# A change to a kernel

A Trainium2 kernel in Tile. Each change is traced through the code before it is run; then its result is given, and at the end why.

## The inputs

From the reference program:

~~~python
D_MODEL = 1024
BATCH = 1
SEQ = 256
DEPTH = 2
DEC_BATCH = 8
DEC_SEQ = 8
PAST_LEN = 2048
PAGE_SIZE = 128
N_MIXERS = 2
N_LRU = (DEPTH + 1) // 2
N_RWKV = DEPTH // 2
D_RNN = D_MODEL
LRU_BLOCKS = 4
LRU_BLOCK_W = D_RNN // LRU_BLOCKS
CONV_W = 4
RG_C = 8.0
HEAD_SIZE = 64
RWKV_HEADS = D_MODEL // HEAD_SIZE
D_DECAY_LORA = 64
D_AAA_LORA = 64
D_MV_LORA = 32
D_GATE_LORA = 160
D_FF = 2816
FFN_RES = 0.5
N_MOD = 9
NORM_EPS = 1e-6
GN_EPS = HEAD_SIZE * 1e-5
kernel_name = 'hybrid_rglru_rwkv7_adaln_macaron_step'
~~~

## The kernel

This version passes the check below. Parts that the changes do not touch are left out, as marked.

~~~python
from contextlib import ExitStack
import numpy as np
import concourse.bass as bass
import concourse.tile as tile
from concourse import mybir
from concourse._compat import with_exitstack
F32 = mybir.dt.float32
F32R = mybir.dt.float32r
AF = mybir.ActivationFunctionType
ALU = mybir.AluOpType
PSUM = bass.MemoryType.PSUM
DRAM = bass.MemoryType.DRAM
D = 1024
NT = D // 128
TP, NB, TS = 256, 8, 8
T = TP + NB * TS
# ... lines 17 to 23 left out
DECAY = float(np.exp(-0.5))
# ... lines 25 to 73 left out
def trunk_kernel(ctx: ExitStack, tc: tile.TileContext, I: dict, O: dict, upto=99):
    nc = tc.nc
    const = ctx.enter_context(tc.tile_pool(name="const", bufs=1))
    big = ctx.enter_context(tc.tile_pool(name="big", bufs=1))
# ... lines 78 to 80 left out
    X = [big.tile([128, NT, T], F32, tag="x", name="x")]
# ... lines 82 to 86 left out
    eye = const.tile([128, 128], F32, name="eye")
# ... lines 88 to 93 left out
    def v(name, i):
        return vec[:, V[name], i:i + 1]
    def s3(ap):
        return ap.rearrange("p (b t) -> p b t", t=TS)
# ... lines 98 to 108 left out
    class Ada:
# ... lines 110 to 121 left out
        def finish(self):
# ... lines 123 to 129 left out
            dst = mod[:, m:m + 2].rearrange("p m (h c) b -> p (m h) c b", h=2)
            bias = adab[:, m:m + 2].rearrange("p m (h c u) -> p (m h) c u", h=2, u=1)
# ... lines 132 to 141 left out
    class Norm:
# ... lines 143 to 151 left out
        def scale(self, i):
# ... lines 153 to 169 left out
        def tile(self, i):
            if self.sc is not None:
                if i == 0:
                    self.shift_cols()
                self.scale(i)
            self.stats(i)
        def finish(self, psum, tag="ada"):
# ... lines 177 to 188 left out
    st = {}
    def item(blocks, fn):
        items.append((blocks, fn))
    def ada_items(p, halves=(0, 1)):
        out = []
        for k in range(NT):
            for h in halves:
                def fn(w, k=k, h=h):
                    if (k, h) == (0, halves[0]):
                        st["ada", p] = Ada(p, halves, stat, st["psum"])
                    st["ada", p].step(w[0], k, h)
                out.append(([(I["ada_w"][p, k, h], False, 1024)], fn))
        out.append(([], None))
        out.append(([], lambda w: st["ada", p].finish()))
        return out
# ... lines 204 to 211 left out
            ps = st["psum"] = es.enter_context(tc.tile_pool(name=f"ffps{l}{s}", bufs=1, space=PSUM))
# ... lines 213 to 265 left out
    def lru_items(nxt):
        out = []
        L = {}
        def seg(t):
            return t[:, 0:TP + 3], t[:, TP + 3:CW].rearrange("p (b t) -> p b t", t=TS + 3)
        def start(w):
            es = L["es"] = ExitStack()
            P = L["p"] = es.enter_context(tc.tile_pool(name="lru", bufs=1))
            L["t"] = es.enter_context(tc.tile_pool(name="lrut", bufs=2))
            st["psum"] = es.enter_context(tc.tile_pool(name="lrups", bufs=1, space=PSUM))
# ... lines 276 to 282 left out
                L[n] = P.tile([128, NT, T], dt, name="L" + n)
            st["norm"].finish(st["psum"])
        out.append(([], start))
        def rec(w, i):
# ... lines 287 to 302 left out
            for o, src, w_ in ((xc[:, 0:TP], p_, TP), (s3(xc[:, TP:T]), s_, TS)):
                sl = (lambda j: src[:, j:j + TP]) if w_ == TP else (lambda j: src[:, :, j:j + TS])
                nc.vector.tensor_scalar(o, sl(0), v("cw0", i), v("conv_b", i), op0=ALU.mult, op1=ALU.add)
                for j in (1, 2, 3):
                    nc.vector.scalar_tensor_tensor(out=o, in0=sl(j), scalar=v(f"cw{j}", i), in1=o, op0=ALU.mult, op1=ALU.add)
            nc.scalar.copy(out=L["xch"][:, i], in_=xc)
            nc.vector.tensor_tensor(out=L["xcl"][:, i], in0=xc, in1=L["xch"].bitcast(F32)[:, i], op=ALU.subtract)
            if i == NT - 1:
                nc.scalar.dma_start(out=O["conv"], in_=L["nconv"])
        for i in range(NT):
            out.append(([(I["lru_in"][NT + i], True, 1024)], lambda w, i=i: rec(w, i)))
        def gates(w, n):
            psum, tmp = st["psum"], L["t"]
            wh, wl = w[0]
            for s in range(2):
                i = 2 * n + s
                for g, dst, b in ((0, "r", "gb_r"), (1, "a", "gb_i")):
# ... lines 320 to 327 left out
                    nc.scalar.activation(out=L[dst][:, i], in_=ps[:, :T], func=AF.Sigmoid, bias=v(b, i))
                nc.vector.tensor_tensor(out=L["xc"][:, i], in0=L["xc"][:, i], in1=L["a"][:, i], op=ALU.mult)
        def recur(w, n):
# ... lines 331 to 333 left out
            for i in ii:
                a, r = L["a"][:, i], L["r"][:, i]
                nc.scalar.activation(out=a, in_=r, func=AF.Exp, scale=cls[:, i:i + 1])
                th[i] = tmp.tile([128, T], F32, tag="th", name="th")
                nc.scalar.activation(out=th[i], in_=r, func=AF.Tanh, scale=ncls[:, i:i + 1])
                sq = tmp.tile([128, T], F32, tag="sqa", name="sqa")
                nc.scalar.activation(out=sq, in_=a, func=AF.Square)
                nc.vector.scalar_tensor_tensor(out=th[i], in0=sq, scalar=1.0, in1=th[i], op0=ALU.add, op1=ALU.mult)
            for i in ii:
                nc.scalar.activation(out=th[i], in_=th[i], func=AF.Sqrt)
            for i in ii:
                a, u = L["a"][:, i], L["xc"][:, i]
                nc.vector.tensor_tensor(out=u, in0=u, in1=th[i], op=ALU.mult)
                a0, u0 = s3(a[:, TP:T])[:, :, 0], s3(u[:, TP:T])[:, :, 0]
                t = tmp.tile([128, NB], F32, tag="ah", name="ah")
                nc.vector.tensor_tensor(out=t, in0=a0, in1=L["h0"][:, i], op=ALU.mult)
                nc.vector.tensor_tensor(out=u0, in0=u0, in1=t, op=ALU.add)
                nc.vector.memset(a0, 0.0)
                hs = L["r"][:, i]
                nc.vector.tensor_tensor_scan(hs, a, u, 0.0, op0=ALU.mult, op1=ALU.add)
                nc.gpsimd.tensor_copy(out=L["nh"][:, i, 0:1], in_=hs[:, TP - 1:TP])
                nc.gpsimd.tensor_copy(out=L["nh"][:, i, 1:9], in_=s3(hs[:, TP:T])[:, :, TS - 1])
            if n == 3:
                nc.scalar.dma_start(out=O["lru_h"], in_=L["nh"])
        def gate(w, i):
# ... lines 359 to 362 left out
            nc.scalar.copy(out=sr, in_=ps[:, T:NC])
            g = L["gb"][:, i]
            nc.vector.tensor_tensor(out=g, in0=ps[:, :T], in1=rstd, op=ALU.mult)
            nc.vector.tensor_tensor(out=s3(g[:, TP:T]), in0=s3(g[:, TP:T]), in1=bc(sr[:, 1:9]), op=ALU.add)
            nc.vector.tensor_scalar(g[:, 0:TP], g[:, 0:TP], sr[:, 0:1], None, op0=ALU.add)
        def mix(i0, i1):
# ... lines 369 to 371 left out
            for i in range(i0, i1):
                y = tmp.tile([128, T], F32, tag="y", name="y")
                nc.vector.tensor_tensor(out=y, in0=L["r"][:, i], in1=L["gb"][:, i], op=ALU.mult)
                nc.scalar.copy(out=L["yh"][:, i], in_=y)
                nc.vector.tensor_tensor(out=L["yl"][:, i], in0=y, in1=L["yh"].bitcast(F32)[:, i], op=ALU.subtract)
        for n in range(4):
            out.append(([(I["lru_gate"][n], True, 1024)], lambda w, n=n: gates(w, n)))
            out.append(([(I["lru_in"][2 * n], True, 1024)], lambda w, n=n: gate(w, 2 * n)))
            out.append(([], lambda w, n=n: recur(w, n)))
            out.append(([(I["lru_in"][2 * n + 1], True, 1024)], lambda w, n=n: gate(w, 2 * n + 1)))
# ... lines 382 to 385 left out
            ps = st["psum"].tile([128, 512], F32, tag="mm", bufs=5, name="po")
# ... lines 387 to 391 left out
        for m in range(NT):
            out.append(([(I["lru_out"][m], True, 1024)], lambda w, m=m: outm(w, m)))
        return out
    def final(w):
        es = ExitStack()
        ps = es.enter_context(tc.tile_pool(name="fps", bufs=1, space=PSUM))
# ... lines 398 to 400 left out
        for i in range(NT):
            nc.vector.scalar_tensor_tensor(out=y[:, i], in0=X[0][:, i], scalar=v("gain", i), in1=rstd, op0=ALU.mult, op1=ALU.mult)
            if i % 2:
                (nc.sync if i % 4 == 1 else nc.scalar).dma_start(out=O["y"][:, i - 1:i + 1], in_=y[:, i - 1:i + 1])
        es.close()
    def rwkv_items(nxt):
        out = []
        R = {}
        C5 = 5
        def it(fn, blocks=()):
            out.append((list(blocks), fn))
        def c5(ap):
            return ap.rearrange("p (c t) -> p c t", t=64)
        def start(w):
            st["adatag"] = "p7"
            es = R["es"] = ExitStack()
# ... lines 417 to 423 stand in the diff
            R["h"] = P.tile([128, NT, T], F32, tag="h", name="h")
            R["d"] = P.tile([128, NT, T], F32, tag="d", name="d")
# ... lines 426 to 432 stand in the diff
            R["nsh"] = P.tile([128, NT, 9], F32, name="nsh")
            R["gneps"] = P.tile([128, 1], F32, name="gneps")
            nc.gpsimd.memset(R["gneps"], GN_EPS)
            nc.gpsimd.memset(R["zwa"], 0.0)
# ... lines 437 to 442 stand in the diff
            h, d = R["h"][:, i], R["d"][:, i]
            sc, sh = mod[:, 13, i], mod[:, 12, i]
            nc.vector.tensor_tensor(out=h, in0=X[0][:, i], in1=rstd, op=ALU.mult)
            nc.scalar.activation(out=h[:, 0:TP], in_=h[:, 0:TP], func=AF.Identity, scale=sc[:, 0:1], bias=sh[:, 0:1])
            hs, ds = s3(h[:, TP:T]), s3(d[:, TP:T])
            nc.vector.tensor_tensor(out=hs, in0=hs, in1=bc(sc[:, 1:9]), op=ALU.mult)
            nc.vector.tensor_tensor(out=hs, in0=hs, in1=bc(sh[:, 1:9]), op=ALU.add)
            nc.vector.tensor_tensor(out=d[:, 1:TP], in0=h[:, 0:TP - 1], in1=h[:, 1:TP], op=ALU.subtract)
            nc.gpsimd.tensor_scalar(d[:, 0:1], h[:, 0:1], -1.0, None, op0=ALU.mult)
            nc.gpsimd.tensor_tensor(out=ds[:, :, 1:], in0=hs[:, :, 0:TS - 1], in1=hs[:, :, 1:], op=ALU.subtract)
            nc.gpsimd.tensor_tensor(out=ds[:, :, 0], in0=R["shift"][:, i], in1=hs[:, :, 0], op=ALU.subtract)
            nc.gpsimd.tensor_copy(out=R["nsh"][:, i, 0:1], in_=h[:, TP - 1:TP])
            nc.gpsimd.tensor_copy(out=R["nsh"][:, i, 1:9], in_=hs[:, :, TS - 1])
            if i == NT - 1:
                nc.scalar.dma_start(out=O["shift"], in_=R["nsh"])
                R["xd"] = R["dram"].tile([128, NT, T], F32, name="x_dram")
                nc.scalar.dma_start(out=R["xd"], in_=X[0])
        def xm(j, i, o):
            nc.vector.scalar_tensor_tensor(out=o, in0=R["d"][:, i], scalar=v(f"mu{j}", i), in1=R["h"][:, i],
                                           op0=ALU.mult, op1=ALU.add)
        def part(i, j, o):
            t = R["tp"].tile([128, T], F32, tag="xm", bufs=4, name="xm")
            xm(j, i, t)
            nc.scalar.copy(out=o[0][:, i], in_=t)
            nc.vector.tensor_tensor(out=o[1][:, i], in0=t, in1=o[0].bitcast(F32)[:, i], op=ALU.subtract)
        def pair(*at):
            return tuple(pool.tile([128, NT, T], F32R, tag=n, name="xm" + n) for pool, n in at)
        def lora_start(w):
            R["xm", 1] = pair((big, "xh"), (big, "xl"))
            R["lw"] = R["p"].tile([128, NT, 288], F32, tag="MPb", name="lw")
            nc.scalar.dma_start(out=R["lw"], in_=I["lora1"])
        it(lora_start)
        def lora(w, i):
            if i == 0:
                R["ps_l"] = [st["psum"].tile([128, 512], F32, tag=f"p{n}", name="ps_l") for n in (2, 3, 4)]
            pw, pa, pb = R["ps_l"]
            lw = R["lw"][:, i]
            kw = dict(start=(i == 0), stop=(i == NT - 1))
            for j, o, c0, c1 in ((3, pw[0:64], 0, 64), (4, pw[64:128], 64, 128), (5, pa, 128, 256), (5, pb[0:32], 256, 288)):
                if c0 < 256:
# ... lines 483 to 489 stand in the diff
                nc.scalar.activation(out=R["sg"][:, 0], in_=pa[:, :T], func=AF.Sigmoid)
                nc.scalar.activation(out=R["sg"][0:32, 1], in_=pb[0:32, :T], func=AF.Sigmoid)
# ... lines 492 to 498 stand in the diff
            it(fn, bl)
        def proj(w, j, i):
            ps = st["psum"].tile([128, 512], F32, tag=f"p{i % 2}", name="ps_p")
            mm3(ps, T, w[0], R["xm", j], 0, NT, True, True)
            return ps
        def proj_rk(w, j, i):
            ps = proj(w, j, i)
            nc.scalar.copy(out=R["AR"][:, i, :, 1 - j, :], in_=c5(ps[:, :T]))
        def part_r(w, i):
            if i == 0:
                R["xm", 0] = pair((big, "x"), (R["p"], "MPb"))
            part(i, 0, R["xm", 0])
        def part_v(w, i):
            if i == 0:
                R["xm", 2] = pair((big, "xh"), (big, "xl"))
            part(i, 2, R["xm", 2])
        def prep_start(w):
            P, tp = R["p"], R["tp"]
            R["Dp"] = [tp.tile([128, C5, 2, 2, 64], F32, name=f"Dp{b}") for b in range(2)]
            for t in R["Dp"]:
                nc.gpsimd.memset(t[64:128, :, 0], 0.0)
                nc.gpsimd.memset(t[0:64, :, 1], 0.0)
            R["MP"] = {0: P.tile([128, 32, 2, 64], F32, tag="MPa", name="MP")}
            R["Dt"] = {}
            R["Mp"] = R["dram"].tile([64, 64, 64], F32, name="Mp")
            R["Ms"] = R["dram"].tile([16, 64, 64], F32, name="Ms")
        def mp(m):
            return R["MP"][m // 32][:, m % 32]
        def prep(w, i):
            tp, psum = R["tp"], st["psum"]
            AR = R["AR"][:, i]
            if i % 4 == 0:
                R["Dt"][i // 4] = R["p"].tile([128, 4, C5, 128], F32, tag="hd"[i // 4], name="Dt")
            if i == 4:
                R["MP"][1] = R["p"].tile([128, 32, 2, 64], F32, tag="MPb", name="MP")
            MP, MS = R["MP"][i // 4][:, 8 * (i % 4):8 * (i % 4) + 8], R["MS"][:, 2 * i:2 * i + 2]
            k, r = AR[:, :, 0, :], AR[:, :, 1, :]
            Dp = R["Dp"][i % 2]
            w2a2 = w[0]
            zw = psum.tile([128, 512], F32, tag="p2", name="zw")
            nc.tensor.matmul(zw[:, :T], w2a2[:, :128], R["zwa"][:, 0], start=True, stop=True)
            za = psum.tile([128, 512], F32, tag="p3", name="za")
            nc.tensor.matmul(za[:, :T], w2a2[:, :128], R["zwa"][:, 1], start=True, stop=True)
            L = tp.tile([128, T], F32, tag="L", bufs=1, name="L")
# ... lines 543 to 554 stand in the diff
            Ps = Pd[:, 260:].rearrange("p (b t) -> p b t", t=9)
            nc.gpsimd.memset(Pp[:, :, 0], 1.0)
# ... lines 557 to 578 stand in the diff
            for c in range(C5):
                nc.tensor.matmul(pn[0:64, c * 64:c * 64 + 64], sq[:, c * 64:c * 64 + 64], R["sel"], start=True, stop=True)
            pb = psum.tile([128, 512], F32, tag="p3", name="pb")
            nc.tensor.matmul(pb[:, :T], R["bones"], pr, start=True, stop=True)
            nc.scalar.copy(out=R["bv"][:, i], in_=pb[:, :T])
            nd2 = R["nd2"][:, i]
            nc.vector.tensor_scalar(nd2, c5(pn[0:64, :T])[:, :, 0:2], 1e-24, -2.0, op0=ALU.max, op1=ALU.mult)
            nc.vector.reciprocal(out=nd2, in_=nd2)
            for n, (c0, c1) in enumerate(((0, 2), (2, 4), (4, 5))):
                g = psum.tile([128, 2, 2, 128], F32, tag=f"p{4 + n % 2}", name="g")
                for c in range(c0, c1):
                    for h in range(2):
                        nc.tensor.matmul(g[:, c - c0, h], Dp[:, c, h].rearrange("p e t -> p (e t)"),
                                         AR[:, c].rearrange("p e t -> p (e t)"), start=True, stop=True)
                m = R["mask"][:, 0 if n < 2 else 1]
                nn = 2 * (c1 - c0)
                o = MP[:, 4 * n:4 * n + 4] if n < 2 else MS
                nc.vector.tensor_tensor(out=o.rearrange("p m e t -> p m (e t)"),
# ... lines 597 to 615 stand in the diff
            if i < NT:
                it(lambda w, i=i: proj_rk(w, 0, i), [(I["rkv"][0, i], True, 1024)])
            for k in range(2 * i, 2 * i + 2):
                if k < NT:
                    it(lambda w, k=k: part_v(w, k))
            if i:
                it(lambda w, i=i - 1: prep(w, i), [(I["w2a2"][i - 1], False, 128)])
        def solve(N, X, tm, n):
            Xf = X.rearrange("p s t -> p (s t)")
            nc.gpsimd.memset(Xf, 0.0)
            nc.gpsimd.memset(Xf[:, 0:n * n:n + 1], 1.0)
            for q in range(n - 1, 0, -1):
                t = tm.rearrange("p s t -> p (s t)")[:, 0:q * (n - q)].rearrange("p (s t) -> p s t", t=n - q)
                nc.vector.tensor_tensor(out=t, in0=N[:, 0:q, q:q + 1].to_broadcast([128, q, n - q]),
                                        in1=X[:, q:q + 1, q:n].to_broadcast([128, q, n - q]), op=ALU.mult)
                nc.vector.tensor_tensor(out=X[:, 0:q, q:n], in0=X[:, 0:q, q:n], in1=t, op=ALU.add)
        def diag(d, n, b):
            return d[:, n * b:n * b + n, n * b:n * b + n]
        def invert_s(w):
            R["es_prep"].close()
            tp = R["sp"] = R["es"].enter_context(tc.tile_pool(name="smp", bufs=1))
# ... lines 637 to 642 stand in the diff
            X = ti.tile([128, 8, 8], F32, name="Xs")
            tm = ti.tile([128, 8, 8], F32, name="ts")
            for b in range(NB):
                (nc.sync if b % 2 else nc.scalar).dma_start(out=N[16 * b:16 * b + 16], in_=diag(R["Ms"], TS, b))
            solve(N, X, tm, 8)
            for b in range(NB):
                (nc.sync if b % 2 else nc.scalar).dma_start(out=diag(R["Ms"], TS, b), in_=X[16 * b:16 * b + 16])
            nc.sync.dma_start(out=R["MS"][0:64, :, 0], in_=R["Ms"].rearrange("m s t -> s m t"))
        def invert_p(w):
            ti = R["ti"]
            N = ti.tile([128, 32, 32], F32, tag="N", name="N")
            X = ti.tile([128, 32, 32], F32, tag="X", name="X")
# ... lines 655 to 667 stand in the diff
            R["X0T"] = [ti.tile([32, 32, 32], F32, tag=n, name="X0T") for n in ("N", "tm")]
            R["XD"] = ti.tile([128, 2, 16, 32], F32, tag="X", name="XD")
            for e in range(2):
                nc.scalar.dma_start(out=R["X0T"][e], in_=R["xt"][32 * e:32 * e + 32].rearrange("m s t -> s m t"))
            for q in range(4):
                nc.sync.dma_start(out=R["XD"][32 * q:32 * q + 32, 0], in_=xd[1, 16 * q:16 * q + 16].rearrange("m s t -> s m t"))
            for b in range(2):
                s = slice(32 * b, 32 * b + 32)
                for a in range(2):
                    (nc.sync if b else nc.scalar).dma_start(out=R["MP"][a][s, :, 0, s],
                                                            in_=xd[b, 32 * a:32 * a + 32].rearrange("m s t -> s m t"))
        it(invert_s)
        it(invert_p)
        def vproj_all(w, i):
            ps = proj(w, 2, i)
            nc.scalar.copy(out=R["v"][:, i], in_=ps[:, :T])
        def v_start(w):
            R["v"] = big.tile([128, NT, T], F32, tag="x", name="v")
        def v_tok(w, i):
# ... lines 687 to 695 stand in the diff
                for c in range(c0, c1):
                    nc.tensor.matmul(vt[64:128, c - c0], vv[:, c * 64:c * 64 + 64], eye, start=True, stop=True)
                nc.scalar.copy(out=uv[:, c0:c1].rearrange("p c h v -> p c (h v)"), in_=vt[64:128, 0:c1 - c0])
            nc.vector.tensor_tensor(out=R["bv"][:, i], in0=R["bv"][:, i], in1=vv, op=ALU.mult)
# ... lines 700 to 712 stand in the diff
            y = psum.tile([128, 16, 32], F32, tag="p3", name="x01")
            for j in range(16):
                for q in range(4):
                    m = 16 * q + j
                    nc.tensor.matmul(z[32 * q:32 * q + 32, j], mp(m)[0:32, 0, 32:64], R["X0T"][m // 32][:, m % 32],
                                     start=True, stop=True)
            zs = R["XD"][:, 1]
            nc.vector.tensor_copy(out=zs, in_=z)
            for j in range(16):
                for q in range(4):
                    s = slice(32 * q, 32 * q + 32)
                    nc.tensor.matmul(y[s, j], zs[s, j], R["XD"][s, 0, j], start=True, stop=True)
            for q in range(4):
                nc.vector.tensor_copy(out=R["MP"][q // 2][0:32, 16 * (q % 2):16 * (q % 2) + 16, 0, 32:64], in_=y[32 * q:32 * q + 32])
        def reload(w):
            X[0] = big.tile([128, NT, T], F32, tag="x", name="x")
            nc.scalar.dma_start(out=X[0], in_=R["xd"])
# ... lines 730 to 736 stand in the diff
            nc.scalar.copy(out=uv[0:64, 0:4], in_=ps[0:64])
            nc.gpsimd.memset(R["MP"][i // 4][64:128, 8 * (i % 4):8 * (i % 4) + 8, 0], 0.0)
        for i in range(NT):
            it(lambda w, i=i: w0(w, i))
        def uvd(i):
            return R["UV"][i // 4][:, i % 4], R["Dt"][i // 4][:, i % 4]
        def smp(w, i):
            tp, psum = R["sp"], st["psum"]
            AR, M = R["AR"][:, i, 4], R["MS"][:, 2 * i:2 * i + 2]
            uv, dt = uvd(i)
            S0 = w[0].rearrange("p (b h v) -> p b h v", b=NB, h=2)
            ars = tp.tile([128, 4, 2, 16], F32, tag="ars", bufs=2, name="ars")
            nc.scalar.copy(out=ars.rearrange("p b e t -> p e b t"), in_=AR.rearrange("p e (b t) -> p e b t", t=16))
# ... lines 750 to 752 left out
            for b in range(NB):
                q, r = b // 4, 32 * (b % 4)
                nc.tensor.matmul(p1[r:r + 32, q], ars[:, b // 2].rearrange("p e t -> p (e t)"), S0[:, b].rearrange("p h v -> p (h v)"), start=True, stop=True)
            w1 = tp.tile([128, 2, 128], F32, tag="w1", bufs=2, name="w1")
            nc.scalar.copy(out=w1, in_=p1)
            for q in range(2):
                nc.tensor.matmul(pw[0:64].rearrange("p h v -> p (h v)"), R["exa"][:, q], w1[:, q], start=(q == 0), stop=False)
# ... lines 760 to 762 left out
            nc.scalar.copy(out=uv[0:64, 4], in_=pw[0:64])
            for h in range(2):
                nc.tensor.matmul(pu[0:64, h], M[:, h, 0], uv[:, 4, h], start=True, stop=True)
            nd = R["nd2"][:, i, 4].rearrange("p (h u) -> p h u", u=1).to_broadcast([64, 2, 64])
            nc.vector.tensor_tensor(out=uv[0:64, 4], in0=pu[0:64], in1=nd, op=ALU.mult)
            for h in range(2):
                o = py[64 * h:64 * h + 64]
                for q in range(2):
                    nc.tensor.matmul(o, w1[:, q, 64 * h:64 * h + 64], R["exr"][:, q], start=(q == 0), stop=False)
                nc.tensor.matmul(o, uv[:, 4, h], M[:, h, 1], start=False, stop=True)
            nc.scalar.copy(out=AR[:, 1], in_=py)
            pst = psum.tile([128, NB, 64], F32, tag="p6", name="pss")
            for h in range(2):
                s = slice(64 * h, 64 * h + 64)
                um = tp.tile([128, NB, 64], F32, tag="um", bufs=2, name="um")
                (nc.gpsimd if h else nc.vector).tensor_tensor(out=um, in0=uv[:, 4, h:h + 1].to_broadcast([128, NB, 64]),
                                        in1=R["tokm"].rearrange("p (b u) -> p b u", u=1).to_broadcast([128, NB, 64]), op=ALU.mult)
                nc.tensor.matmul(pst[s].rearrange("p b v -> p (b v)"), dt[:, 4, s], um.rearrange("p b v -> p (b v)"), start=True, stop=True)
            so = tp.tile([128, NB, 64], F32, tag="so", bufs=2, name="so")
            for h in range(2):
                s = slice(64 * h, 64 * h + 64)
                nc.vector.tensor_tensor(out=so[s], in0=pst[s], in1=S0[s, :, h], op=ALU.add)
            pc = R["PC"][:, i, 4:12].rearrange("p (b u) -> p b u", u=1).to_broadcast([128, NB, 64])
            nc.gpsimd.tensor_tensor(out=so, in0=so, in1=pc, op=ALU.mult)
            nc.sync.dma_start(out=O["wkv_s"][:, i], in_=so)
        it(back)
        it(double)
        def chunk_start(w):
            R["es_inv"].close()
# ... lines 792 to 797 stand in the diff
        it(chunk_start)
        def ch_w(w, c, g):
            AR, S = R["AR"], R["S"][c % 2]
            ps = st["psum"].tile([128, 4, 128], F32, tag=f"p{g}", name="pw")
            for j in range(4):
                i = 4 * g + j
                nc.tensor.matmul(ps[0:64, j], AR[:, i, c, 0], S[:, i].rearrange("p h v -> p (h v)"), start=True, stop=True)
            u = R["UV"][g][0:64, :, c].rearrange("p i h v -> p i (h v)")
            nc.vector.tensor_tensor(out=u, in0=ps[0:64], in1=u, op=ALU.add)
        def ch_u(w, c, g):
            ps = st["psum"].tile([128, 4, 2, 64], F32, tag=f"p{g}", name="pu")
            for j in range(4):
                i = 4 * g + j
                uv, _ = uvd(i)
                for h in range(2):
                    nc.tensor.matmul(ps[0:64, j, h], mp(8 * i + 2 * c + h)[:, 0], uv[:, c, h], start=True, stop=True)
# ... lines 814 to 835 stand in the diff
                R["py"] = st["psum"].tile([128, NT, 64], F32, tag="p2", name="py")
            ps = R["py"]
            for j in range(4):
                i = 4 * g + j
                uv, _ = uvd(i)
                for h in range(2):
                    o = ps[64 * h:64 * h + 64, i]
                    if c:
                        nc.tensor.matmul(o, S[:, i, h], AR[:, i, c, 1], start=True, stop=False)
                    nc.tensor.matmul(o, uv[:, c, h], mp(8 * i + 2 * c + h)[:, 1], start=(c == 0), stop=True)
            if g == 1:
                nc.scalar.copy(out=AR[:, :, c, 1], in_=ps)
        def gn(w, c):
            tp, Y = R["tc"], R["AR"][:, :, c, 1]
# ... lines 850 to 874 stand in the diff
            R["tc"] = R["es_ch"].enter_context(tc.tile_pool(name="cmb", bufs=1))
            R["zh"] = R["p"].tile([128, NT, T], F32R, tag="h", name="zh")
            R["zl"] = R["p"].tile([128, NT, T], F32R, tag="d", name="zl")
        it(wkv_out)
        def comb(w, i):
            tp = R["tc"]
            pg = st["psum"].tile([128, 512], F32, tag=f"p{i % 2}", name="pg2")
            for e in range(2):
                nc.tensor.matmul(pg[:, :T], w[0][:, 128 * e:128 * e + 128], R["sg"][:, e], start=(e == 0), stop=(e == 1))
            z = tp.tile([128, T], F32, tag="z", bufs=2, name="z")
            nc.vector.scalar_tensor_tensor(out=c5(z), in0=R["AR"][:, i, :, 1], scalar=v("ln_w", i), in1=c5(R["bv"][:, i]),
                                           op0=ALU.mult, op1=ALU.add)
            nc.vector.scalar_tensor_tensor(out=z, in0=z, scalar=v("ln_b", i), in1=pg[:, :T], op0=ALU.add, op1=ALU.mult)
            nc.scalar.copy(out=R["zh"][:, i], in_=z)
            nc.vector.tensor_tensor(out=R["zl"][:, i], in0=z, in1=R["zh"].bitcast(F32)[:, i], op=ALU.subtract)
        for i in range(NT):
            it(lambda w, i=i: comb(w, i), [(I["g2"][i], False, 256)])
# ... lines 892 to 894 left out
            ps = st["psum"].tile([128, 512], F32, tag=f"p{2 + m % 4}", name="po")
# ... lines 896 to 902 left out
        for m in range(NT):
            it(lambda w, m=m: outm(w, m), [(I["wo"][m], True, 1024)])
        return out
    def interleave(a, fill, lo, hi):
        out, n = [], 0
        for j, it in enumerate(a):
            out.append(it)
# ... lines 910 to 913 left out
    def load(w):
        es = st["es0"] = ExitStack()
        st["psum"] = es.enter_context(tc.tile_pool(name="ps0", bufs=1, space=PSUM))
        nc.scalar.dma_start(out=sct, in_=I["c"])
        nc.scalar.dma_start(out=eye, in_=I["eye"])
        nc.scalar.dma_start(out=adab, in_=I["ada_b"])
        nc.scalar.dma_start(out=X[0], in_=I["x"])
        nc.scalar.dma_start(out=vec, in_=I["vec"])
# ... lines 922 to 925 left out
    def lam(w):
# ... lines 927 to 931 left out
        nc.scalar.activation(out=e, in_=ab, func=AF.Exp, scale=-1.0)
        nc.vector.tensor_scalar(s, e, 2.0, None, op0=ALU.add)
        nc.vector.reciprocal(out=s, in_=s)
        nc.vector.tensor_tensor(out=s, in0=s, in1=e, op=ALU.mult)
        nc.vector.tensor_tensor(out=q, in0=s, in1=s, op=ALU.mult)
        nc.vector.tensor_scalar(e, q, 1.0 / 17, 1.0 / 15, op0=ALU.mult, op1=ALU.add)
        for c in (13, 11, 9, 7, 5, 3, 1):
            nc.vector.tensor_tensor(out=e, in0=e, in1=q, op=ALU.mult)
            nc.vector.tensor_scalar(e, e, 1.0 / c, None, op0=ALU.add)
        nc.vector.tensor_tensor(out=e, in0=e, in1=s, op=ALU.mult)
        nc.vector.tensor_scalar(neg, neg, 0.0, None, op0=ALU.max)
        nc.vector.scalar_tensor_tensor(out=neg, in0=e, scalar=2.0, in1=neg, op0=ALU.mult, op1=ALU.add)
# ... lines 944 to 947 left out
    def scale0(w):
        n = st["norm"]
        for i in range(NT):
            n.scale(i)
# ... lines 952 to 959 left out
    a0, a1 = ada_items(0, (1,)), ada_items(0, (0,))
# ... lines 961 to 968 left out
    items.extend(interleave(a, ada_items(1) + ada_items(2), 2, 40))
    items.extend(b)
    lru = lru_items(lambda: Norm(7, 6))
    items.extend(interleave(lru, ada_items(3) + ada_items(4) + ada_items(5), 1, 30))
# ... lines 973 to 975 left out
    if upto > 0:
        a, b = ffn_items(1, 0, 11, lambda: Norm())
        items.extend(interleave(a, ada_items(6), 2, 40))
# ... lines 979 to 984 left out
    def dump(w):
        nc.sync.dma_start(out=O["x"], in_=X[0])
    if "x" in O:
        item([], dump)
    blocks = [b for bl, _ in items for b in bl]
    W = Weights(nc, rawp, N_RAW, splp, N_SPLIT, blocks)
    if True:
        for bl, fn in items:
            if fn is not None:
                fn(W.take(len(bl)))
            W.drop(len(bl))
def lay_inputs(i):
    A = {k: np.asarray(v) for k, v in i.items()}
    c = np.ascontiguousarray
    def feat(a):
        return c(a.reshape(a.shape[0], NT, 128).transpose(2, 1, 0))
    def blocks(w):
        k, m = w.shape
        return w.reshape(k // 128, 128, m // 128, 128).transpose(2, 1, 0, 3).reshape(m // 128, 128, k)
    R = {}
    R["x"] = feat(np.concatenate([A["x_prompt"][0], A["x_sample"].reshape(NB * TS, D)]))
    cc = np.concatenate([A["c_prompt"], A["c_sample"], np.zeros((32 - 9, D), np.float32)])
    R["c"] = feat(cc)
    w = np.concatenate([A["ada_w"][0], A["ada_w"][1]], axis=1)
    R["ada_w"] = c(w.reshape(NT, 128, 9, 2, 1024).transpose(2, 0, 3, 1, 4))
    R["ada_b"] = c(A["ada_b"].reshape(18, NT, 128).transpose(2, 0, 1))
    R["ffn_in"] = c(np.stack([np.stack([blocks(A["ffn_w_in"][l, s]) for s in range(2)]) for l in range(2)]))
    R["ffn_out"] = c(np.stack([np.stack([blocks(A["ffn_w_out"][l, s]) for s in range(2)]) for l in range(2)]))
# ... lines 1013 to 1021 left out
    R["vec"] = c(np.stack(vecs).reshape(len(VECS), NT, 128).transpose(2, 0, 1))
    R["lru_h"] = feat(A["state_lru_h"][0])
    R["lru_conv"] = c(A["state_lru_conv"][0].reshape(NB, 3, NT, 128).transpose(3, 2, 0, 1))
    R["eye"] = np.eye(128, dtype=np.float32)
    R["rkv"] = c(np.stack([blocks(A["rwkv_w_rkv"][0, j]) for j in range(3)]))
    R["wo"] = c(blocks(A["rwkv_w_o"][0]))
    R["lora1"] = c(np.concatenate([A["rwkv_w1"][0], A["rwkv_a1"][0], A["rwkv_g1"][0]], 1).reshape(NT, 128, 288).transpose(1, 0, 2))
    R["w2a2"] = c(np.concatenate([A["rwkv_w2"][0], A["rwkv_a2"][0]], 0).reshape(128, NT, 128).transpose(1, 0, 2))
    g2 = np.concatenate([A["rwkv_g2"][0], np.zeros((96, D), np.float32)], 0)
    R["g2"] = c(g2.reshape(2, 128, NT, 128).transpose(2, 1, 0, 3).reshape(NT, 128, 256))
    R["shift"] = feat(A["state_rwkv_shift"][0])
    wkv = np.zeros((NT, 2, 64, NB, 2, 64), np.float32)
    for h in range(2):
        wkv[:, h, :, :, h] = A["state_rwkv_wkv"][0].reshape(NB, NT, 2, 64, 64)[:, :, h].transpose(1, 3, 0, 2)
# ... lines 1036 to 1038 left out
def constants():
    f = np.float32
    s, t = np.arange(64)[:, None], np.arange(64)[None]
    same = s // TS == t // TS
    m = np.stack([np.concatenate([(s < t) & q, (s <= t) & q], 1) for q in (np.ones((64, 64), bool), same)], 1)
    R = {"mask": np.concatenate([m, m], 0).astype(f)}
# ... lines 1045 to 1050 stand in the diff
    R["tokm"] = (p[:, None] % 64 // TS == np.arange(NB)[None]).astype(f)
    ex = np.zeros((2, 128, 2, 64), f)
    for e in range(2):
        for b in range(NB):
            for k in range(TS):
                ex[e, 32 * (b % 4) + 16 * e + TS * (b % 2) + k, b // 4, TS * b + k] = 1
    R["exa"], R["exr"] = ex[0], ex[1]
    return R
OUTS = {"y": [128, NT, T], "lru_h": [128, NT, 9], "conv": [128, NT, 9, 3], "shift": [128, NT, 9],
        "wkv_p": [128, NT, 64], "wkv_s": [128, NT, NB, 64]}
def kernel(**inputs):
# ... lines 1062 to 1065 left out
    for name, a in lay_inputs(inputs).items():
        arrays[f"in_{name}"] = a
        ins[name] = nc.dram_tensor(f"in_{name}", a.shape, mybir.dt.from_np(a.dtype), kind="ExternalInput").ap()
    for name, shape in OUTS.items():
        outs[name] = nc.dram_tensor(f"out_{name}", shape, F32, kind="ExternalOutput").ap()
# ... lines 1071 to 1073 left out
    got = {name: np.asarray(r[f"out_{name}"]) for name in OUTS}
    def rows(a):
        return a.transpose(2, 1, 0).reshape(a.shape[2], D)
    y, h, sh = rows(got["y"]), rows(got["lru_h"]), rows(got["shift"])
    cv = got["conv"].transpose(2, 3, 1, 0).reshape(9, 3, D)
    wp = got["wkv_p"].reshape(2, 64, NT, 64).transpose(2, 0, 3, 1).reshape(1, 1, 16, 64, 64)
    ws = got["wkv_s"].reshape(2, 64, NT, NB, 64).transpose(3, 2, 0, 4, 1).reshape(1, NB, 16, 64, 64)
    out = (y[:TP].reshape(1, TP, D), y[TP:].reshape(NB, TS, D), h[:1][None], cv[:1][None], sh[:1][None], wp,
           h[1:][None], cv[1:][None], sh[1:][None], ws)
    return tuple(np.ascontiguousarray(o) for o in out)
~~~

## The check

Each version is built for the chip and then run in the instruction-level simulator with its race detector on. The run must end, and the outputs must be finite and agree with the reference within bounds. A version can fail by a data race, a semaphore race, a deadlock, NaN or inf, wrong values, a read of memory that it has not written, or a refusal by the build. The simulator fills memory that was never written with NaN and refuses most reads of bytes that still belong to an earlier tile. Tile gives a tile its slot at its first write; tiles of one tag take their slots in the order in which the code first writes them, while other ready work may be reordered; a deadlock over slots is found when the kernel is built. The race detector takes semaphore waits and drains, with what follows from them, as order. Queue order serves between TensorE's matmuls and transposes, except in the row-tile case below; on another engine it does not order a compute instruction's write after an earlier compute instruction's read, whatever the distance. It also counts as data races, when nothing orders them, two engines on one PSUM bank and 32-partition quadrant, reads included; two matmuls from different row tiles of one tiling mode into one bank and quadrant; and two Pool instructions in which different Q7 cores both read or both write the same 16 partitions, the cores being counted from each operand's start partition. A wait on an engine's compute instruction covers its earlier compute instructions. Most reads of SBUF or PSUM bytes last written under another tensor's name are refused, padding included.

## Change 1, to the kernel above

~~~diff
--- before.py
+++ after.py
@@ -417,7 +417,7 @@
             P = R["p"] = es.enter_context(tc.tile_pool(name="rw", bufs=1))
             R["dram"] = es.enter_context(tc.tile_pool(name="rwd", bufs=1, space=DRAM))
             st["psum"] = es.enter_context(tc.tile_pool(name="rwps", bufs=1, space=PSUM))
-            for n, sh in (("mask", [128, 2, 128]), ("bones", [128, 128]), ("sel", [128, 64]), ("reset", [128, T]),
+            for n, sh in (("mask", [128, 2, 128]), ("bones", [128, 128]), ("sel", [128, 64]),
                           ("shift", [128, NT, NB])):
                 R[n] = P.tile(sh, F32, name="c_" + n)
                 nc.scalar.dma_start(out=R[n], in_=I[n])
@@ -426,7 +426,7 @@
             R["AR"] = P.tile([128, NT, C5, 2, 64], F32, name="AR")
             R["MS"] = P.tile([128, 16, 2, 64], F32, name="MS")
             R["bv"] = P.tile([128, NT, T], F32, name="bv")
-            R["zwa"] = P.tile([128, 2, T], F32, name="zwa")
+            R["zwa"] = P.tile([128, 2, T], F32, tag="zwa", name="zwa")
             R["sg"] = P.tile([128, 2, T], F32, name="sg")
             R["PC"] = P.tile([128, NT, 12], F32, name="PC")
             R["nd2"] = P.tile([64, NT, C5, 2], F32, name="nd2")
@@ -437,6 +437,8 @@
             nc.gpsimd.memset(R["sg"], 0.0)
             R["es_prep"] = ExitStack()
             R["tp"] = R["es_prep"].enter_context(tc.tile_pool(name="prep", bufs=1))
+            R["reset"] = R["tp"].tile([128, T], F32, name="c_reset")
+            nc.scalar.dma_start(out=R["reset"], in_=I["reset"])
             st["norm"].finish(st["psum"], "p0")
         it(start)
         def hd(w, i):
@@ -483,7 +485,6 @@
                     t = R["tp"].tile([128, T], F32, tag="xm", bufs=4, name="xm")
                     xm(j, i, t)
                 nc.tensor.matmul(o[:, :T], lw[:, c0:c1], t, **kw)
-            part(i, 1, R["xm", 1])
             if i == NT - 1:
                 nc.scalar.activation(out=R["zwa"][0:64, 0], in_=pw[0:64, :T], func=AF.Tanh)
                 nc.scalar.copy(out=R["zwa"][64:128, 1], in_=pw[64:128, :T])
@@ -492,7 +493,7 @@
         ada7 = ada_items(7)
         for i in range(NT):
             it(lambda w, i=i: hd(w, i))
-            it(lambda w, i=i: lora(w, i))
+            it(lambda w, i=i: part(i, 1, R["xm", 1]))
             for bl, fn in ada7[2 * i:2 * i + 2]:
                 it(fn, bl)
         for bl, fn in ada7[16:]:
@@ -543,12 +544,12 @@
             a = tp.tile([128, T], F32, tag="a", bufs=1, name="a")
             nc.scalar.activation(out=L, in_=zw[:, :T], func=AF.Tanh, scale=0.5, bias=hv[:, 0, i:i + 1])
             nc.scalar.activation(out=a, in_=za[:, :T], func=AF.Tanh, scale=0.5, bias=hv[:, 1, i:i + 1])
-            nc.vector.tensor_scalar(L, L, 0.5, 0.5, op0=ALU.mult, op1=ALU.add)
+            nc.scalar.activation(out=L, in_=L, func=AF.Copy, scale=0.5, bias=0.5)
             nc.vector.tensor_tensor_scan(L, R["reset"], L, 0.0, op0=ALU.mult, op1=ALU.add)
-            kk = tp.tile([128, 2, T], F32, tag="kk", bufs=1, name="kk")
-            ap = tp.tile([128, 2, T], F32, tag="ap", bufs=1, name="ap")
+            kk = tp.tile([128, C5, 2, 64], F32, tag="kk", bufs=1, name="kk")
+            ap = tp.tile([128, C5, 2, 64], F32, tag="ap", bufs=1, name="ap")
             sq = tp.tile([128, T], F32, tag="sq", bufs=1, name="sqk")
-            nc.scalar.activation(out=c5(kk[:, 0]), in_=k, func=AF.Copy, scale=v("k_k", i))
+            nc.scalar.activation(out=kk[:, :, 0], in_=k, func=AF.Copy, scale=v("k_k", i))
             nc.scalar.activation(out=c5(sq), in_=k, func=AF.Square, scale=v("k_k", i))
             Pd = tp.tile([128, 4 * 65 + NB * 9], F32, tag="Pd", bufs=1, name="Pd")
             Pp = Pd[:, 0:260].rearrange("p (c t) -> p c t", t=65)
@@ -557,22 +558,21 @@
             nc.gpsimd.memset(Ps[:, :, 0], 1.0)
             nc.scalar.activation(out=Pp[:, :, 1:], in_=c5(L[:, 0:TP]), func=AF.Exp, scale=-DECAY)
             nc.scalar.activation(out=Ps[:, :, 1:], in_=s3(L[:, TP:T]), func=AF.Exp, scale=-DECAY)
-            nc.scalar.activation(out=ap[:, 1], in_=L, func=AF.Exp, scale=DECAY)
+            nc.scalar.activation(out=ap[:, :, 1], in_=c5(L), func=AF.Exp, scale=DECAY)
             nc.gpsimd.tensor_copy(out=R["PC"][:, i, 0:4], in_=Pp[:, :, 64])
             nc.gpsimd.tensor_copy(out=R["PC"][:, i, 4:12], in_=Ps[:, :, 8])
-            t = kk[:, 1]
+            t = tp.tile([128, T], F32, tag="xm", bufs=4, name="tk")
             nc.vector.tensor_scalar(t, a, 1.0, hv[:, 2, i:i + 1], op0=ALU.subtract, op1=ALU.mult)
-            nc.vector.scalar_tensor_tensor(out=c5(t), in0=c5(t), scalar=1.0, in1=k, op0=ALU.add, op1=ALU.mult)
-            nc.vector.scalar_tensor_tensor(out=ap[:, 0], in0=a, scalar=1.0, in1=ap[:, 1], op0=ALU.add, op1=ALU.mult)
+            nc.vector.scalar_tensor_tensor(out=kk[:, :, 1], in0=c5(t), scalar=1.0, in1=k, op0=ALU.add, op1=ALU.mult)
+            nc.vector.scalar_tensor_tensor(out=ap[:, :, 0], in0=c5(a), scalar=1.0, in1=ap[:, :, 1], op0=ALU.add, op1=ALU.mult)
             pr = tp.tile([128, T], F32, tag="L", bufs=1, name="pr")
-            nc.vector.scalar_tensor_tensor(out=c5(pr), in0=r, scalar=v("r_k", i), in1=c5(t), op0=ALU.mult, op1=ALU.mult)
+            nc.vector.scalar_tensor_tensor(out=c5(pr), in0=r, scalar=v("r_k", i), in1=kk[:, :, 1], op0=ALU.mult, op1=ALU.mult)
+            nc.vector.tensor_tensor(out=k[:, 0:4], in0=kk[:, 0:4, 0], in1=Pp[:, :, 0:64], op=ALU.mult)
+            nc.vector.tensor_tensor(out=s3(k[:, 4]), in0=s3(kk[:, 4, 0]), in1=Ps[:, :, 0:TS], op=ALU.mult)
+            nc.vector.tensor_tensor(out=kk, in0=kk, in1=ap, op=ALU.mult)
             for h in range(2):
                 s = slice(64 * h, 64 * h + 64)
-                nc.vector.tensor_tensor(out=Dp[s, :, h].rearrange("p c e t -> p e c t"),
-                                        in0=kk[s].rearrange("p e (c t) -> p e c t", t=64),
-                                        in1=ap[s].rearrange("p e (c t) -> p e c t", t=64), op=ALU.mult)
-            nc.vector.tensor_tensor(out=k[:, 0:4], in0=c5(kk[:, 0, 0:TP]), in1=Pp[:, :, 0:64], op=ALU.mult)
-            nc.vector.tensor_tensor(out=s3(k[:, 4]), in0=s3(kk[:, 0, TP:T]), in1=Ps[:, :, 0:TS], op=ALU.mult)
+                nc.scalar.copy(out=Dp[s, :, h], in_=kk[s])
             nc.vector.tensor_tensor(out=r[:, 0:4], in0=r[:, 0:4], in1=Pp[:, :, 1:], op=ALU.mult)
             nc.vector.tensor_tensor(out=s3(r[:, 4]), in0=s3(r[:, 4]), in1=Ps[:, :, 1:], op=ALU.mult)
             pn = psum.tile([128, 512], F32, tag="p2", name="pn")
@@ -597,19 +597,20 @@
                                         in0=g[:, 0:c1 - c0].rearrange("p c h t -> p (c h) t"),
                                         in1=m.rearrange("p (u t) -> p u t", u=1).to_broadcast([128, nn, 128]), op=ALU.mult)
             nd = nd2.rearrange("p c (h u) -> p (c h) u", u=1)
-            for o, d, n0, n1, dst in ((MP, R["Mp"], 0, 8, 8 * i), (MS, R["Ms"], 8, 10, 2 * i)):
-                ma = o[0:64, :, 0]
-                nc.vector.tensor_tensor(out=ma, in0=ma, in1=nd[:, n0:n1].to_broadcast([64, n1 - n0, 64]), op=ALU.mult)
-                nc.sync.dma_start(out=d[dst:dst + n1 - n0].rearrange("m s t -> s m t"), in_=ma)
+            ma = MS[0:64, :, 0]
+            nc.vector.tensor_tensor(out=ma, in0=ma, in1=nd[:, 8:10].to_broadcast([64, 2, 64]), op=ALU.mult)
+            for d, m, dst in ((R["Mp"], MP, 8 * i), (R["Ms"], MS, 2 * i)):
+                nc.sync.dma_start(out=d[dst:dst + m.shape[1]].rearrange("m s t -> s m t"), in_=m[0:64, :, 0])
             Dt = R["Dt"][i // 4][:, i % 4]
             for n, (c0, c1) in enumerate(((0, 4), (4, 5))):
                 dt = psum.tile([128, 4, 128], F32, tag=f"p{6 + n}", name="dt")
                 for c in range(c0, c1):
-                    for h in range(2):
-                        nc.tensor.matmul(dt[:, c - c0], Dp[:, c, h].rearrange("p e t -> p (e t)"), eye, start=(h == 0), stop=(h == 1))
+                    nc.tensor.matmul(dt[:, c - c0], kk[:, c].rearrange("p e t -> p (e t)"), eye, start=True, stop=True)
                 nc.scalar.copy(out=Dt[:, c0:c1], in_=dt[:, 0:c1 - c0])
         for i in range(NT):
             it(lambda w, i=i: proj_rk(w, 1, i), [(I["rkv"][1, i], True, 1024)])
+            it(lambda w, i=i: lora(w, i))
+        for i in range(NT):
             it(lambda w, i=i: part_r(w, i))
         it(prep_start)
         for i in range(NT + 1):
@@ -637,6 +638,8 @@
             for n, sh in (("tokm", [128, NB]), ("exa", [128, 2, 64]), ("exr", [128, 2, 64])):
                 R[n] = tp.tile(sh, F32, name="c_" + n)
                 nc.scalar.dma_start(out=R[n], in_=I[n])
+            R["selT"] = R["p"].tile([128, 4, 128], F32, tag="zwa", name="c_selT")
+            nc.scalar.dma_start(out=R["selT"], in_=I["selT"])
             es = R["es_inv"] = ExitStack()
             ti = R["ti"] = es.enter_context(tc.tile_pool(name="inv", bufs=1))
             N = ti.tile([128, 8, 8], F32, name="Ns")
@@ -655,13 +658,22 @@
             tm = ti.tile([128, 32, 32], F32, tag="tm", name="tm")
             for b in range(2):
                 nc.sync.dma_start(out=N[64 * b:64 * b + 64], in_=diag(R["Mp"], 32, b))
+            ndc = ti.tile([64, 64], F32, name="ndc")
+            nc.vector.tensor_copy(out=ndc.rearrange("p (i c h) -> p i c h", i=NT, c=4), in_=R["nd2"][:, :, 0:4])
+            pt = st["psum"].tile([128, 512], F32, tag="p2", name="pt")
+            ndt = ti.tile([128, 32], F32, name="ndt")
+            for b in range(2):
+                nc.tensor.matmul(pt[64 * b:64 * b + 64, 0:32], ndc, eye[0:64, 32 * b:32 * b + 32], start=True, stop=True)
+            nc.vector.tensor_copy(out=ndt, in_=pt[:, 0:32])
+            ndt = ndt.rearrange("p (s u) -> p s u", u=1)
+            nc.vector.tensor_tensor(out=N, in0=N, in1=ndt.to_broadcast([128, 32, 32]), op=ALU.mult)
             solve(N, X, tm, 32)
             xt = R["xt"] = R["dram"].tile([64, 32, 32], F32, name="xt_d")
             xd = R["xd2"] = R["dram"].tile([2, 64, 32, 32], F32, name="xd_d")
             for b in range(2):
                 (nc.sync if b else nc.scalar).dma_start(out=xd[b], in_=X[64 * b:64 * b + 64])
             XT = ti.tile([64, 32, 32], F32, tag="tm", name="XT")
-            nc.vector.tensor_copy(out=XT, in_=X[0:64].rearrange("p s t -> p t s"))
+            nc.vector.tensor_tensor(out=XT, in0=X[0:64].rearrange("p s t -> p t s"), in1=ndt[0:64].to_broadcast([64, 32, 32]), op=ALU.mult)
             nc.scalar.dma_start(out=xt, in_=XT)
         def back(w):
             ti, xd = R["ti"], R["xd2"]
@@ -687,9 +699,8 @@
             psum = st["psum"]
             if i == 0:
                 R["UV"] = [big.tile([128, 4, C5, 2, 64], F32, tag=n, name="UV") for n in ("xh", "xl")]
-                for u in R["UV"]:
-                    nc.gpsimd.memset(u[0:64], 0.0)
             vv = R["v"][:, i]
+            nc.gpsimd.memset(R["UV"][i // 4][0:64, i % 4], 0.0)
             uv = R["UV"][i // 4][64:128, i % 4]
             for n, (c0, c1) in enumerate(((0, 4), (4, 5))):
                 vt = psum.tile([128, 4, 128], F32, tag=f"p{2 + n}", name="vt")
@@ -700,13 +711,8 @@
         it(v_start)
         for i in range(NT):
             it(lambda w, i=i: vproj_all(w, i), [(I["rkv"][2, i], True, 1024)])
-        ada8 = ada_items(8)
         for i in range(NT):
             it(lambda w, i=i: v_tok(w, i))
-            for bl, fn in ada8[2 * i:2 * i + 2]:
-                it(fn, bl)
-        for bl, fn in ada8[16:]:
-            it(fn, bl)
         def double(w):
             psum = st["psum"]
             z = psum.tile([128, 16, 32], F32, tag="p2", name="z")
@@ -730,7 +736,7 @@
         it(reload)
         def w0(w, i):
             uv = R["UV"][i // 4][:, i % 4]
-            ps = st["psum"].tile([128, 4, 2, 64], F32, tag=f"p{4 + i % 2}", name="pw0")
+            ps = st["psum"].tile([128, 4, 2, 64], F32, tag=f"p{i % 2}", name="pw0")
             for c in range(4):
                 for h in range(2):
                     nc.tensor.matmul(ps[0:64, c, h], mp(8 * i + 2 * c + h)[:, 0], uv[:, c, h], start=True, stop=True)
@@ -792,6 +798,7 @@
             es = R["es_ch"] = ExitStack()
             tp = R["tc"] = es.enter_context(tc.tile_pool(name="chk", bufs=1))
             R["S"] = [tp.tile([128, NT, 2, 64], F32, name=f"S{b}") for b in range(2)]
+            R["Su"] = tp.tile([128, NT, 64], F32, name="Su")
             for s in R["S"]:
                 nc.gpsimd.memset(s[0:64, :, 1], 0.0)
                 nc.gpsimd.memset(s[64:128, :, 0], 0.0)
@@ -814,22 +821,22 @@
             nd = R["nd2"][:, 4 * g:4 * g + 4, c].rearrange("p i (h u) -> p i h u", u=1).to_broadcast([64, 4, 2, 64])
             nc.vector.tensor_tensor(out=R["UV"][g][0:64, :, c], in0=ps[0:64], in1=nd, op=ALU.mult)
         def ch_s(w, c, g):
-            S, Sn = R["S"][c % 2], R["S"][(c + 1) % 2]
+            Sn = R["S"][(c + 1) % 2]
             ps = st["psum"].tile([128, 4, 64], F32, tag=f"p{g}", name="pst")
             for j in range(4):
                 i = 4 * g + j
                 uv, dt = uvd(i)
                 for h in range(2):
                     nc.tensor.matmul(ps[64 * h:64 * h + 64, j], dt[:, c, 64 * h:64 * h + 64], uv[:, c, h], start=True, stop=True)
-            for h in range(2):
-                s = slice(64 * h, 64 * h + 64)
-                o = Sn[s, 4 * g:4 * g + 4, h]
-                pc = R["PC"][s, 4 * g:4 * g + 4, c:c + 1].to_broadcast([64, 4, 64])
-                if c:
-                    nc.vector.tensor_tensor(out=o, in0=ps[s], in1=S[s, 4 * g:4 * g + 4, h], op=ALU.add)
-                    nc.vector.tensor_tensor(out=o, in0=o, in1=pc, op=ALU.mult)
-                else:
-                    nc.vector.tensor_tensor(out=o, in0=ps[s], in1=pc, op=ALU.mult)
+            o = R["Su"][:, 4 * g:4 * g + 4]
+            pc = R["PC"][:, 4 * g:4 * g + 4, c:c + 1].to_broadcast([128, 4, 64])
+            if c:
+                nc.vector.tensor_tensor(out=o, in0=ps, in1=o, op=ALU.add)
+            nc.vector.tensor_tensor(out=o, in0=o if c else ps, in1=pc, op=ALU.mult)
+            if c < 3:
+                for h in range(2):
+                    s = slice(64 * h, 64 * h + 64)
+                    nc.scalar.copy(out=Sn[s, 4 * g:4 * g + 4, h], in_=o[s])
         def ch_y(w, c, g):
             AR, S = R["AR"], R["S"][c % 2]
             if g == 0:
@@ -850,25 +857,33 @@
             pm = st["psum"].tile([128, NT, 64], F32, tag="p3", name="pm")
             nc.tensor.matmul(pm, R["bones"], Y, start=True, stop=True)
             nc.vector.scalar_tensor_tensor(out=Y, in0=pm, scalar=-1.0 / 64, in1=Y, op0=ALU.mult, op1=ALU.add)
-            t = tp.tile([128, NT, 64], F32, tag="gn", bufs=2, name="gn")
+            t = tp.tile([128, NT, 64], F32, tag="gn", bufs=1, name="gn")
             nc.scalar.activation(out=t, in_=Y, func=AF.Square)
-            pv = st["psum"].tile([128, NT, 64], F32, tag="p3", name="pv")
-            nc.tensor.matmul(pv, R["bones"], t, start=True, stop=True)
-            nc.scalar.activation(out=t, in_=pv, func=AF.Sqrt, scale=1.0 / 64, bias=R["gneps"])
-            nc.vector.reciprocal(out=t, in_=t)
-            nc.vector.tensor_tensor(out=Y, in0=Y, in1=t, op=ALU.mult)
+            pv = st["psum"].tile([128, 2, 64], F32, tag="p3", name="pv")
+            for j in range(4):
+                nc.tensor.matmul(pv[32 * j:32 * j + 32], R["sel"][:, 0:32], t[:, 2 * j:2 * j + 2], start=True, stop=True)
+            rs = tp.tile([128, 2, 64], F32, tag="gnr", bufs=2, name="gnr")
+            nc.scalar.activation(out=rs, in_=pv, func=AF.Sqrt, scale=1.0 / 64, bias=R["gneps"])
+            nc.vector.reciprocal(out=rs, in_=rs)
+            pr = st["psum"].tile([128, NT, 64], F32, tag="p3", name="pr")
+            for j in range(4):
+                nc.tensor.matmul(pr[:, 2 * j:2 * j + 2], R["selT"][:, j], rs, start=True, stop=True)
+            nc.vector.tensor_tensor(out=Y, in0=pr, in1=Y, op=ALU.mult)
         for c in range(4):
             for f in (ch_w, ch_u, ch_s, ch_y)[(c == 0):]:
                 for g in range(2):
                     it(lambda w, f=f, c=c, g=g: f(w, c, g))
             it(lambda w, c=c: gn(w, c))
+        ada8 = ada_items(8)
         for i in range(NT):
             it(lambda w, i=i: smp(w, i), [(I["wkv"][i], False, 1024)])
+            if i >= 4:
+                for bl, fn in ada8[4 * (i - 4):4 * (i - 3)]:
+                    it(fn, bl)
+        for bl, fn in ada8[16:]:
+            it(fn, bl)
         def wkv_out(w):
-            S = R["S"][0]
-            for h in range(2):
-                s = slice(64 * h, 64 * h + 64)
-                nc.scalar.dma_start(out=O["wkv_p"][s], in_=S[s, :, h])
+            nc.scalar.dma_start(out=O["wkv_p"], in_=R["Su"])
             gn(w, 4)
             R["es_ch"].close()
             R["es_ch"] = ExitStack()
@@ -1045,6 +1060,7 @@
     p = np.arange(128)
     R["bones"] = (p[:, None] // 64 == p[None] // 64).astype(f)
     R["sel"] = (p[:, None] // 64 == np.arange(64)[None]).astype(f)
+    R["selT"] = np.stack([p[:, None] == 32 * j + p[None] // 64 for j in range(4)], 1).astype(f)
     n = np.arange(T)
     first = np.where(n < TP, n % 64 == 0, (n - TP) % TS == 0)
     R["reset"] = np.ascontiguousarray(np.broadcast_to((~first).astype(f), (128, T)))
~~~

### Trace

1. The hunks in order.
- `reset` leaves pool `rw` for pool `prep`; `zwa` gets tag "zwa".
- `part(i, 1, ...)` leaves `lora` and takes its place in the `hd` loop; `lora` moves behind `proj_rk(w, 1, i)`; `part_r` gets its own loop.
- `prep`: the affine on `L` moves to ScalarE; `kk`, `ap` become [128,5,2,64]; `t` joins tag "xm"; `Dp` is copied from `kk`; the `nd` scaling of `MP` is removed; `dt` is one matmul from `kk`.
- `invert_s`: `selT` [128,4,128] on tag "zwa".
- `invert_p`: `ndc`, `pt` (p2), `ndt`; `N` and `XT` are scaled.
- `v_tok`: memset per `i`; `ada8` moves into the `smp` loop; `w0` goes from p4/p5 to p0/p1.
- `Su` [128,8,64] holds the state; `gn` uses `sel`, `selT`, `rs`, three p3 tiles; `wkv_p` is stored from `Su`.

2. Moved `lora`. It allocates p2, p3, p4 at `i == 0` and now runs between `proj_rk` calls on p0/p1: disjoint banks. Is `lw` released in time? `lw` and the second tile of `R["xm", 0]` share "MPb". All eight `lora` calls now precede `part_r(0)`, so the last read of `lw` does not depend on the new tile. Tag "x": `X[0]` was stored to `xd` in `hd(7)`. `h` and `d` are read by `lora` before `Dt` takes tags "h" and "d" in `prep(0)` and `prep(4)`; `part_v` finishes at loop trip 3, and `prep(0)` sits at trip 1, an order the diff leaves alone, and `part_v` waits on nothing from `prep`'s `Dt` except through slots. For "xm" (4 slots): trip 0 takes two tiles, trip 1 two, then `tk`. Each `xm` tile is read out by its own `part`; `tk` is read once, before the `Dt` copy. No cycle forms.

3. `prep` operands. `activation(..., func=AF.Copy, scale=0.5, bias=0.5)` uses immediates. The Trainium skill, "ScalarE: Activation LUTs", states that scale and bias may be immediates; about a builder check on Copy with nonzero bias the Trainium skill does not say. This stays a risk of refusal.
`kk[:, :, 0]` = k·k_k, `kk[:, :, 1]` = (t+1)·k, both written before `kk * ap`. `pr` reads `kk[:, :, 1]` and the two `k` updates read `kk[:, :, 0]` before the in-place product in program order; Tile tracks that WAR. `pr` reads unscaled `r`, as before. `Dp[s, :, h]` [64,5,2,64] matches `kk[s]`, same start partition. Old `dt` summed `Dp[:, c, 0]^T + Dp[:, c, 1]^T`, whose halves are complementary zeros: the sum is `kk[:, c]^T`. Equal.

4. Removed scaling of `MP`. `Mp[m]` now holds raw N[s,t], m = 8i+2c+h. `ndc[s, (i c h)]` has the same column order. `matmul(pt[64b:64b+64, 0:32], ndc, eye[0:64, 32b:32b+32])` gives pt[64b+m, s] = nd[32b+s, m]. `N[64b+m]` is diagonal block b of matrix m, row s: the broadcast `ndt[p, s]` along t scales row s correctly. Both matmuls use rows 0:64 and disjoint quadrants, so neither the row-tile rule nor the written-bits apply. `N` and `ndt` both start at partition 0.

5. Off-diagonal block. `double` reads `mp(m)[0:32, 0, 32:64]`, formerly D0·N01, now N01. z[t,a] = Σ_s N01[s,t]·X0T[s,a]. With `XT[m, a', b'] = X[m, b', a']·ndt[m, a']`, the factor follows a', the column of X0. `X0T[s, m, t] = xt[m, s, t]` = X0[t,s]·nd[s], so the contraction index s carries nd[s] of block 0 (`ndt[0:64]` is b = 0). The product is X0·D0·N01, as before. `xd` stores unscaled `X`. `MP[0:64, :, 0]` diagonal blocks are overwritten by `back`, the upper right by `double`; the lower-left block is masked to zero by `s < t`, so its missing scale is harmless. `MS` keeps its scaling with `nd[:, 8:10]`.

6. `selT` on "zwa": `zwa` is 2·320·4 = 2560 B, `selT` 2048 B, so no growth. The last `zwa` read is in `prep(7)`, before `invert_s`. `reset` only moves; it is read in `prep` alone on the printed lines. Pool `chk` gains `Su` 2048 B and `gnr` 1024 B and loses 2048 B of "gn". Pool `inv` gains 384 B. No total can be formed.

7. `v_tok`: `UV[i//4][0:64, i%4]` is zeroed for i = 0..7, covering both tiles. Is the first write of each tag legal? `UV[0]` ("xh") is first written at i = 0, `UV[1]` at i = 4, after all `vproj_all`. The memsets on Pool write disjoint bytes with the same start partition 0, so the same cores serve the same partitions. `w0` on p0/p1: single matmuls with start and stop, read by `scalar.copy`; each tag has one slot, released in order.

8. State. c = 0: `Su` = ps·pc over all 128 partitions (h = 0, 1 write both halves), first write before any read; copy to `S[1]`. c = 1: (ps+Su)·pc, copy to `S[0]`. c = 2: copy to `S[1]`, which `ch_y(1)` has read earlier in program order. c = 3: `ch_w`, `ch_y` read `S[1]`; no copy; `Su` is the final state, [128,8,64] as `wkv_p`. `S[0]`'s diagonal is first read at c = 2, after the write at c = 1; at c = 0 `ch_w` is skipped and `ch_y` has `if c`. One PSUM input per VectorE instruction.

9. `gn`. `sel[:, 0:32]`: column 0 marks head 0, column 1 head 1, the rest zero. pv[32j+h, u, t] = Σ over head h of t[:, 2j+u, t]; all 32 partitions per quadrant are written, the spare ones 0, giving sqrt(GN_EPS) and a finite reciprocal. `selT[p, j, q]` = (p == 32j + q//64), so pr[q, 2j+u, t] = rs[32j + q//64, u, t]: the right head and tile. Four `start=True` matmuls into one bank clear bits only; per the Trainium skill, "PSUM — Partial Sum Buffer", data stays, and nothing accumulates. p3 chain: `pm` released after the subtract, `pv` after Sqrt, `pr` needs `rs`, which follows `pv`'s read. With `bufs=1`, `t` is released after the four matmuls.

10. `ada8` inside the `smp` loop. `ada8` has 16 steps plus 2; i = 4..7 take slices 0:4 … 12:16, then finish. Which banks? `start` sets `st["adatag"] = "p7"`; printed `smp` uses p6. The allocations of `p1`, `pw`, `pu`, `py` in lines 750 to 752 and the body of `Ada` are left out, so a clash with `Ada`'s tags cannot be tested. One hint: `w0` was on p4/p5 and `v_tok` on p2/p3 while `ada8` ran there, and `ada7` runs with p2–p4 formerly busy; if `Ada` held a tag that `smp` also takes, across `smp` calls, a slot cycle could follow. The printed tag names one bank only. `ada8`'s result is finished before `comb` and `outm`. The weight ring is left out.

11. Weighing. No printed line yields a fault: the rescaling in steps 4 and 5, the state and the group norm reproduce the old values. Open risks, in the order met: refusal of Copy with float bias, SBUF space, a slot deadlock around `ada8`. The riskiest new value path is the unscaled `mp(m)[0:32, 0, 32:64]`, closed by the `XT` multiply with `ndt[0:64]`. The forecast is a pass, with moderate confidence.

Verdict before the run: it passes the check (chance of passing: 66 in 100).

### Result

The version passed the check.

## Why change 1 passed

A near version failed with a data race:

~~~text
PsumBankConflict: PSUM bank conflict (core 0): PE WRITE(pr_12022) and the earlier PE WRITE(pr_12022) both use PSUM bank 3, partitions 0-31, and nothing orders them: the earlier instruction is PE instruction #6932 and engine PE is only synchronized with PE instructions through #6907. PSUM collision: two Tensor Engine matmuls from different row tiles (stationary operands at SBUF partitions 0 and 32, tiling mode 32x128) write the same PSUM bank quadrant (partitions 0-127 and 0-127) without ordering. The PE array runs different row tiles of one tiling mode concurrently; on trn2 this is NRT error 1004 (PSUM_COLLISION) at 4 or more fp32 columns per matmul and silently wrong sums at 1-2 columns.
[cut]
~~~

From that version to this one:

~~~diff
--- before.py
+++ after.py
@@ -427,5 +427,5 @@
             R["MS"] = P.tile([128, 16, 2, 64], F32, name="MS")
             R["bv"] = P.tile([128, NT, T], F32, name="bv")
-            R["zwa"] = P.tile([128, 2, T], F32, name="zwa")
+            R["zwa"] = P.tile([128, 2, T], F32, tag="zwa", name="zwa")
             R["sg"] = P.tile([128, 2, T], F32, name="sg")
             R["PC"] = P.tile([128, NT, 12], F32, name="PC")
@@ -636,7 +636,9 @@
             R["es_prep"].close()
             tp = R["sp"] = R["es"].enter_context(tc.tile_pool(name="smp", bufs=1))
-            for n, sh in (("tokm", [128, NB]), ("selT", [128, 128]), ("exa", [128, 2, 64]), ("exr", [128, 2, 64])):
+            for n, sh in (("tokm", [128, NB]), ("exa", [128, 2, 64]), ("exr", [128, 2, 64])):
                 R[n] = tp.tile(sh, F32, name="c_" + n)
                 nc.scalar.dma_start(out=R[n], in_=I[n])
+            R["selT"] = R["p"].tile([128, 4, 128], F32, tag="zwa", name="c_selT")
+            nc.scalar.dma_start(out=R["selT"], in_=I["selT"])
             es = R["es_inv"] = ExitStack()
             ti = R["ti"] = es.enter_context(tc.tile_pool(name="inv", bufs=1))
@@ -866,5 +868,5 @@
             pr = st["psum"].tile([128, NT, 64], F32, tag="p3", name="pr")
             for j in range(4):
-                nc.tensor.matmul(pr[:, 2 * j:2 * j + 2], R["selT"][32 * j:32 * j + 32], rs[32 * j:32 * j + 32], start=True, stop=True)
+                nc.tensor.matmul(pr[:, 2 * j:2 * j + 2], R["selT"][:, j], rs, start=True, stop=True)
             nc.vector.tensor_tensor(out=Y, in0=pr, in1=Y, op=ALU.mult)
         for c in range(4):
@@ -1059,5 +1061,5 @@
     R["bones"] = (p[:, None] // 64 == p[None] // 64).astype(f)
     R["sel"] = (p[:, None] // 64 == np.arange(64)[None]).astype(f)
-    R["selT"] = (p[:, None] % 32 == p[None] // 64).astype(f)
+    R["selT"] = np.stack([p[:, None] == 32 * j + p[None] // 64 for j in range(4)], 1).astype(f)
     n = np.arange(T)
     first = np.where(n < TP, n % 64 == 0, (n - TP) % TS == 0)
~~~

The most fragile place is the broadcast of `rs` in `gn`: four matmuls write one p3 tile, `pr`, each on all 128 partitions. The line that keeps it right is `matmul(pr[:, 2 * j:2 * j + 2], R["selT"][:, j], rs, ...)`. Both operands span partitions 0 to 127, so no row tiles arise and TensorE queue order suffices. The quadrant is chosen by data instead, `p == 32 * j + q // 64` in the [128, 4, 128] `selT`. The zero-weighted rows of `rs` stay finite through `gneps`.

The near version sliced `R["selT"][32 * j:32 * j + 32]` and `rs[32 * j:32 * j + 32]`. The message reports two PE writes of `pr_12022` in bank 3 with stationary operands at partitions 0 and 32, which matches j = 0 and j = 1. Disjoint columns did not help.

The rule comes from the message, and the Trainium skill, "PSUM — Partial Sum Buffer", agrees: different row tiles of one tiling mode writing one bank and quadrant without ordering raise error 1004 from 4 fp32 columns up. These matmuls write 128 columns each (chip: not run).

`double`, in the passing kernel, also uses row tiles, but `y[s, j]` gives each its own quadrant.

The trace in hindsight. The forecast was right. Steps 4, 5, 8 and 9 carried it on values. Step 9 checked `pr` for values, written-bits and slot release, and omitted the row-tile test that separates this version from the failing one. Step 11 ranked the unscaled `mp(m)[0:32, 0, 32:64]` as riskiest instead.

Step 10 is false in "`w0` was on p4/p5 ... while `ada8` ran there": all 18 `ada8` items were issued with or right after `v_tok`, before any `w0`. That step also rested on left-out lines (`Ada`, the `smp` allocations, the weight ring), and step 6 formed no space total.

The result settles, for build and simulator, the Copy with `bias=0.5`, SBUF space and the slot cycle around `ada8`.

To carry over. When a change adds several matmuls into one PSUM tile, write down each one's operand start partition and output quadrants. Operands sliced at different 32-partition row tiles of one tiling mode that write the same bank and quadrant, with nothing ordering them, collide even on disjoint columns.
